# A change to a kernel

A Trainium2 kernel in Tile. Each change is traced through the code before it is run; then its result is given, and at the end why.

## The inputs

From the reference program:

~~~python
D_MODEL = 1024
BATCH = 1
SEQ = 1024
DEPTH = 1
CHUNK = 64
Q_BLOCK = 128
SB_HEAD_DIM = 64
SB_HEADS = D_MODEL // 128
SB_WIDTH = SB_HEADS * SB_HEAD_DIM
SSM_WIDTH = D_MODEL // 2
SSM_GROUP = 16
SSM_GROUPS = SSM_WIDTH // SSM_GROUP
SSM_STATE = 64
N_MEM = 256
XA_HEADS = 4
XA_HEAD_DIM = D_MODEL // XA_HEADS
D_FF = 11 * D_MODEL // 4
CONV_WIDTH = 3
RMS_EPS = 1e-6
IN_WIDTH = 3 * SB_WIDTH + SSM_WIDTH + 2 * D_MODEL
kernel_name = "hybrid_stickbreak_s5_memxattn_convffn"
_drawn_inputs = setup_inputs
def setup_inputs(seed: int = 0) -> dict:
    key = jax.random.key(seed)
    ks = jax.random.split(key, 32)
    L, D, G, P, C = DEPTH, D_MODEL, SSM_GROUPS, SSM_STATE, SSM_GROUP
    gain = lambda k: 1.0 + _normal(k, (L, D), 0.05)
    return {
        "x": _normal(ks[0], (BATCH, SEQ, D), 1.0),
        "mem": _normal(ks[1], (BATCH, N_MEM, D), 1.0),
        "norm_mix_pre": gain(ks[2]),
        "norm_mix_post": gain(ks[3]),
        "w_in": _normal(ks[4], (L, D, IN_WIDTH), D ** -0.5),
        "b_gate": _normal(ks[5], (L, 2 * D), 0.01),
        "ssm_a_re": -0.5 + _normal(ks[6], (L, G, P), 0.01),
        "ssm_a_im": jnp.pi * jnp.arange(P, dtype=jnp.float32)[None, None, :] + _normal(ks[7], (L, G, P), 0.01),
        "ssm_log_dt": jax.random.uniform(ks[8], (L, G), jnp.float32, math.log(1e-3), math.log(1e-1)),
        "ssm_b_re": _normal(ks[9], (L, G, P, C), (2 * C) ** -0.5),
        "ssm_b_im": _normal(ks[10], (L, G, P, C), (2 * C) ** -0.5),
        "ssm_c_re": _normal(ks[11], (L, G, C, P), (2 * P) ** -0.5),
        "ssm_c_im": _normal(ks[12], (L, G, C, P), (2 * P) ** -0.5),
        "ssm_d": _normal(ks[13], (L, SSM_WIDTH), 1.0),
        "ssm_w_glu": _normal(ks[14], (L, SSM_WIDTH, SSM_WIDTH), SSM_WIDTH ** -0.5),
        "ssm_b_glu": _normal(ks[15], (L, SSM_WIDTH), 0.01),
        "w_branch_attn": _normal(ks[16], (L, SB_WIDTH, D), SB_WIDTH ** -0.5),
        "w_branch_ssm": _normal(ks[17], (L, SSM_WIDTH, D), SSM_WIDTH ** -0.5),
        "w_out": _normal(ks[18], (L, D, D), D ** -0.5),
        "norm_xa_pre": gain(ks[19]),
        "norm_xa_post": gain(ks[20]),
        "norm_mem": gain(ks[21]),
        "xa_wq": _normal(ks[22], (L, D, D), D ** -0.5),
        "xa_wk": _normal(ks[23], (L, D, D), D ** -0.5),
        "xa_wv": _normal(ks[24], (L, D, D), D ** -0.5),
        "xa_wo": _normal(ks[25], (L, D, D), D ** -0.5),
        "norm_ffn_pre": gain(ks[26]),
        "norm_ffn_post": gain(ks[27]),
        "ffn_w_up": _normal(ks[28], (L, D, 2 * D_FF), D ** -0.5),
        "ffn_conv_w": _normal(ks[29], (L, CONV_WIDTH, 2 * D_FF), CONV_WIDTH ** -0.5),
        "ffn_conv_b": _normal(ks[30], (L, 2 * D_FF), 0.01),
        "ffn_w_down": _normal(ks[31], (L, D_FF, D), D_FF ** -0.5),
    }
def setup_inputs(seed=0):
    import zlib
    import numpy as np
    out = dict(_drawn_inputs(seed))
    spreads = {}
    factors = {'b_gate': 8.0,
     'ssm_a_re': 64.0,
     'ssm_b_re': 3.708,
     'ssm_b_im': 3.676,
     'ssm_c_re': 3.647,
     'ssm_c_im': 3.682,
     'ssm_b_glu': 33.472,
     'ffn_conv_b': 7.978}
    for name, (base, spread) in spreads.items():
        noise = np.random.default_rng([zlib.crc32(name.encode()), seed]).standard_normal(out[name].shape)
        drawn = base * np.exp(spread * noise) if base else spread * noise
        out[name] = __import__('jax').numpy.asarray(drawn.astype(out[name].dtype))
    for name, factor in factors.items():
        out[name] = (out[name] * factor).astype(out[name].dtype)
    return out
~~~

## The kernel

This version passes the check below. Parts that the changes do not touch are left out, as marked.

~~~python
# ... lines 1 to 3 stand in the diff
import concourse.tile as tile
from concourse import mybir
from concourse.masks import make_identity
from concourse._compat import with_exitstack
F32 = mybir.dt.float32
F32R = mybir.dt.float32r
BF16 = mybir.dt.bfloat16
AF = mybir.ActivationFunctionType
ALU = mybir.AluOpType
AX = mybir.AxisListType
PSUM = bass.MemoryType.PSUM
DRAM = bass.MemoryType.DRAM
P = 128
S = 1024
D = 1024
KT = D // P
NF = 22
EPS = 1e-6
NEG = -1e30
WS = 2
LEAD = 5
AHEAD = 8
EARLY_SSM = (10, 12, 14)
EARLY_ATT = ((15, 1), (3, 5), (7, 13), (2, 4, 6))
TWO_PI = 2.0 * math.pi
PI_CLAMP = 3.1415925
MAGIC = 12582912.0
CW1 = 6.28125
CW2 = 0.0019350051879882812
CW3 = TWO_PI - CW1 - CW2
def bc(ap, axis, shape):
    return ap.unsqueeze(axis).to_broadcast(shape)
@with_exitstack
def kernel_body(ctx: ExitStack, tc: tile.TileContext, a: dict, out: bass.AP, dbg=None):
    nc = tc.nc
    V, G, C, T = nc.vector, nc.gpsimd, nc.scalar, nc.tensor
    dma = nc.sync.dma_start
    const = ctx.enter_context(tc.tile_pool(name="const", bufs=1, side="left"))
    wpool = ctx.enter_context(tc.tile_pool(name="wpool", bufs=6, side="left"))
    dpool = ctx.enter_context(tc.tile_pool(name="dpool", bufs=1, space=DRAM))
    ha = ctx.enter_context(tc.tile_pool(name="ha", bufs=4, side="left"))
# ... lines 45 to 50 stand in the diff
    x1_d = dpool.tile([KT, P, D], F32, name="x1_d")
    x2_d = dpool.tile([KT, P, D], F32, name="x2_d")
    sd = [dpool.tile([7, P, 512], F32, name=f"sd{q}") for q in range(NF // 2)]
    td = [dpool.tile([4, P, 512], F32, name=f"td{q}") for q in range(NF // 2)]
    ident = const.tile([P, P], F32, name="ident")
    make_identity(nc, ident)
    identb = const.tile([P, P], BF16, name="identb")
    V.tensor_copy(identb, ident)
    maskb = const.tile([P, P], BF16, name="maskb")
    G.memset(maskb, 0.0)
    G.affine_select(
        out=maskb, in_=maskb, compare_op=ALU.is_gt, fill=NEG, base=0,
        pattern=[[-1, P]], channel_multiplier=1,
    )
    zcol = const.tile([P, 1], F32, name="zcol")
    G.memset(zcol, 0.0)
    mhalf = const.tile([P, 1], F32, name="mhalf")
    G.memset(mhalf, -0.5)
    bgate = const.tile([P, 16], F32, name="bgate")
    bglu = const.tile([P, 4], F32, name="bglu")
    psum = {}
    @contextmanager
    def banks(**tags):
        outer = dict(psum)
        with tc.tile_pool(name="ps_" + "_".join(tags), bufs=1, space=PSUM, reuse_waits="tile") as pool:
            psum.clear()
            psum.update({t: (pool, w, n) for t, (w, n) in tags.items()})
            yield
        psum.clear()
        psum.update(outer)
    def ps(tag):
        pool, w, n = psum[tag]
        return pool.tile([P, w], F32, tag=tag, name="ps_" + tag, bufs=n)
    def four(tag):
        if psum[tag][1] == 512:
            return [ps(tag) for _ in range(4)]
        t = [ps(tag), ps(tag)]
        return [t[0][:, :512], t[0][:, 512:], t[1][:, :512], t[1][:, 512:]]
    class Halves:
        def __init__(self, tag):
            self.tag, self.rest = tag, []
        def __call__(self):
            if not self.rest:
                t = ps(self.tag)
                self.rest = [t[:, 512:], t[:, :512]]
            return self.rest.pop()
    def f(ap):
        return ap.bitcast(F32)
    def wload(src, n=1024, lo=None):
        ws = wpool.tile([P, 1024], F32, tag="ws", name="ws", bufs=WS)
        wl = wpool.tile([P, 1024], F32R, tag="w", name="wl")
        wh = wpool.tile([P, 1024], F32R, tag="w", name="wh")
        dma(ws[:, :n], src)
        C.copy(wh[:, :n], ws[:, :n])
        if lo == "dma":
            C.mul(wl[:, :n], ws[:, :n], -1.0)
            G.dma_start(wl[:, :n], src, accum_op=ALU.add)
            return wh, wl
        (lo or V).tensor_tensor(wl[:, :n], ws[:, :n], f(wh[:, :n]), op=ALU.subtract)
        return wh, wl
    def mm3(acc, sh, sl, mh, ml, first, last):
        T.matmul(acc, sh, mh, start=first, stop=False)
        T.matmul(acc, sh, ml, start=False, stop=False)
        T.matmul(acc, sl, mh, start=False, stop=last)
    def split(dh, dl, src, lo=None):
        C.copy(dh, src)
        (lo or V).tensor_tensor(dl, src, f(dh), op=ALU.subtract)
    def projT_steps(acc, w, nk, hsl):
        wh, wl = w
        for k in range(nk):
            mh, ml = hsl(k)
            mm3(acc, wh[:, k * P:(k + 1) * P], wl[:, k * P:(k + 1) * P], mh, ml, k == 0, k == nk - 1)
            yield
    def projT(acc, w, nk, hsl):
        drain(projT_steps(acc, w, nk, hsl))
    def projN_steps(acc, chunks, stat, lo=None, order=None, have=None):
        have = {} if have is None else have
        order = order or range(len(chunks))
        for c in order:
            if c not in have:
                have[c] = wload(chunks[c], lo=lo)
            wh, wl = have[c]
            for k2 in range(2):
                k = 2 * c + k2
                for i in range(len(acc)):
                    sh, sl = stat(i, k)
                    mm3(acc[i], sh, sl, wh[:, k2 * 512:(k2 + 1) * 512], wl[:, k2 * 512:(k2 + 1) * 512],
                        c == order[0] and k2 == 0, c == order[-1] and k2 == 1)
                    yield
    def projN(acc, chunks, stat, lo=None):
        for _ in projN_steps(acc, chunks, stat, lo):
            pass
        return acc
    class Fill:
        def __init__(self, steps, count, slots):
            self.steps, self.rate, self.due = steps, count / slots, 0.0
        def __call__(self, slots=1):
            self.due += self.rate * slots
            while self.due >= 1.0:
                self.due -= 1.0
                next(self.steps, None)
    def pump(steps, n=1):
        for _ in range(n):
            next(steps, None)
    def drain(steps):
        for _ in steps:
            pass
# ... lines 158 to 165 left out
        G.tensor_tensor(o, r, mhalf, op=ALU.pow)
# ... lines 167 to 169 left out
        C.activation(xn, xt, AF.Square, accum_out=ss[:, 0:1])
        r = rstd_of(pool, ss)
        V.scalar_tensor_tensor(xn, xt, r, gain, op0=ALU.mult, op1=ALU.mult)
# ... lines 173 to 186 left out
    def h_hi(k, sl):
        return hT[0][k // 4][:, k % 4, sl]
    def h_lo(k, sl):
        return hT[1][k // 4][:, k % 4, sl]
    ra = ExitStack()
    ra.enter_context(banks(m=(512, 4), f=(512, 4)))
    pa = ra.enter_context(tc.tile_pool(name="pa", bufs=1, side="right"))
    r0 = ExitStack()
    p0 = r0.enter_context(tc.tile_pool(name="p0", bufs=1, side="right", reuse_waits="tile"))
# ... lines 196 to 204 left out
    def v_quad(qd, lo=None):
        acc = four("f")
# ... lines 207 to 213 left out
    drain(v_quad(0))
    def gate_early(gi, pool, tag, bufs, lo=G):
        w = wload(a["w_in_T"][8 + gi], lo=lo)
        for h in range(2):
            sl = slice(h * 512, (h + 1) * 512)
            acc = ps("f")
            yield from projT_steps(acc, w, KT, lambda k, sl=sl: (h_hi(k, sl), h_lo(k, sl)))
            gt = pool.tile([P, 512], F32, tag=tag, name="glog", bufs=bufs)
            C.activation(gt, acc, AF.Identity, bias=bgate[:, gi:gi + 1])
            dma(g_d[gi][:, sl], gt)
    U = [pa.tile([P, 8, 8, 16], F32, tag="uy", name=f"U{i}", bufs=4) for i in range(4)]
    def u_half(uh):
        acc = projN(four("mf"[uh]), [a["w_in_N"][1, c] for c in range(4)],
                    lambda i, k: (h_hi(k, slice(4 * uh + i, S, 8)), h_lo(k, slice(4 * uh + i, S, 8))))
# ... lines 228 to 233 left out
    pq = rp.enter_context(tc.tile_pool(name="pq", bufs=1, side="right", reuse_waits="tile"))
# ... lines 235 to 250 left out
    G.tensor_tensor(dt, ec, ldt, op=ALU.pow)
    V.tensor_tensor(xr, a_re, dt, op=ALU.mult)
    V.tensor_scalar(xr8, xr, 8.0, None, op0=ALU.mult)
    G.tensor_tensor(mag, ec, xr, op=ALU.pow)
    G.tensor_tensor(rho, ec, xr8, op=ALU.pow)
# ... lines 256 to 261 left out
    V.tensor_scalar(nq, nq, MAGIC, None, op0=ALU.add)
# ... lines 263 to 292 left out
    V.tensor_tensor(den, a_re, a_re, op=ALU.mult)
    V.tensor_tensor(t32, a_im, a_im, op=ALU.mult)
    V.tensor_tensor(den, den, t32, op=ALU.add)
    V.reciprocal(inv, den)
    V.tensor_tensor(cr, nr, a_re, op=ALU.mult)
    V.tensor_tensor(t32, ni, a_im, op=ALU.mult)
    V.tensor_tensor(cr, cr, t32, op=ALU.add)
    V.tensor_tensor(cr, cr, inv, op=ALU.mult)
    V.tensor_tensor(ci, ni, a_re, op=ALU.mult)
    V.tensor_tensor(t32, nr, a_im, op=ALU.mult)
    V.tensor_tensor(ci, ci, t32, op=ALU.subtract)
    V.tensor_tensor(ci, ci, inv, op=ALU.mult)
# ... lines 305 to 313 left out
    V.tensor_scalar(tx2, b2, sg, None, op0=ALU.mult)
    V.tensor_tensor(X, b1, crb, op=ALU.mult)
    V.tensor_tensor(tx, tx2, cib, op=ALU.mult)
    V.tensor_tensor(X, X, tx, op=ALU.add)
    V.tensor_tensor(Xs, tx2, crb, op=ALU.mult)
    V.tensor_tensor(tx, b1, cib, op=ALU.mult)
    V.tensor_tensor(Xs, Xs, tx, op=ALU.subtract)
# ... lines 321 to 374 left out
    def ssm_front(o, q, fill):
# ... lines 376 to 385 left out
        C.copy(E1, ev)
        C.copy(E2[:, :, 0, :], ev[:, :, 1, :])
# ... lines 388 to 394 left out
        V.tensor_tensor(F1, prb, y1b, op=ALU.mult)
        G.tensor_tensor(tq1, pib, y2b, op=ALU.mult)
        V.tensor_tensor(F1, F1, tq1, op=ALU.add)
        V.tensor_tensor(F2, prb, y2b, op=ALU.mult)
        G.tensor_tensor(tq2, pib, y1b, op=ALU.mult)
        G.tensor_tensor(F2, F2, tq2, op=ALU.subtract)
        fill(2)
        u_ps = ps("m")
        for j in range(4):
            T.transpose(u_ps[:, j * P:(j + 1) * P], U[o][:, 4 * q + j].rearrange("p m c -> p (m c)"), ident)
        Ug = pb.tile([P, 4, P], F32, tag="Ug", name="Ug", bufs=2)
        C.copy(Ug, u_ps.rearrange("p (g j) -> p g j", g=4))
        fill(2)
        b_ps, bs_ps = ps("m"), ps("m")
        for j in range(4):
            T.matmul(b_ps[:, j * P:(j + 1) * P], E1[:, j].rearrange("p h n -> p (h n)"), Ug[:, j],
                     start=True, stop=True)
            T.matmul(bs_ps[:, j * P:(j + 1) * P], E2[:, j].rearrange("p h n -> p (h n)"), Ug[:, j],
# ... lines 413 to 419 left out
        G.tensor_tensor(bp, bp, bt, op=ALU.add)
        r = pb.tile(s3, F32, tag="r", name="r")
        for j in range(4):
            V.tensor_tensor_scan(r[:, j], rho[:, g0 + 4 * q + j:g0 + 4 * q + j + 1].to_broadcast([P, P]),
                                 bp[:, j], 0.0, op0=ALU.mult, op1=ALU.add)
        rc = pb.tile(s3, F32, tag="rc", name="rc", bufs=2)
        rsn = pb.tile(s3, F32, tag="rsn", name="rsn", bufs=2)
        G.memset(rc[:, :, 0:1], 0.0)
        G.memset(rsn[:, :, 0:1], 0.0)
        V.tensor_tensor(rc[:, :, 1:P], r[:, :, 0:P - 1], cq[:, :, 0:P - 1], op=ALU.mult)
        G.tensor_tensor(rsn[:, :, 1:P], r[:, :, 0:P - 1], sq[:, :, 0:P - 1], op=ALU.mult)
        return Ug, rc, rsn, F1, F2
    def ssm_back(o, q, fill, Ug, rc, rsn, F1, F2):
        Tt, y8 = octets[o][3:]
        y_ps = ps("m")
        for j in range(4):
            yo = y_ps[:, j * P:(j + 1) * P]
            T.matmul(yo, Ug[:, j], Tt[:, :, 4 * q + j, :], start=True, stop=False)
            T.matmul(yo, rc[:, j], F1[:, j].rearrange("p m c -> p (m c)"), start=False, stop=False)
            T.matmul(yo, rsn[:, j], F2[:, j].rearrange("p m c -> p (m c)"), start=False, stop=True)
            fill()
        C.activation(y8[:, :, 4 * q:4 * q + 4, :].rearrange("p t g c -> p g t c"),
                     y_ps.rearrange("p (g t c) -> p g t c", g=4, t=8), AF.Gelu_apprx_tanh)
        if q == 0:
            return
        yT.append(pa.tile([P, S], F32, tag="uy", name=f"yT{o}", bufs=4))
        yv = yT[o].rearrange("p (j t) -> p t j", t=8)
        for h in range(2):
            yt_ps = ps("m")
            for t in range(4):
                T.transpose(yt_ps[:, t * P:(t + 1) * P], y8[:, 4 * h + t].rearrange("p g c -> p (g c)"), ident)
            C.copy(yv[:, 4 * h:4 * h + 4, :], yt_ps.rearrange("p (t j) -> p t j", t=4))
    def ssm_fill():
        yield from v_quad(1, lo=V)
        for gi in EARLY_SSM:
            yield from gate_early(gi, pa, "vt", 1, lo=V)
    steps = ssm_fill()
    fill = Fill(steps, 32 + 16 * len(EARLY_SSM), 66)
    pend = []
    for n in range(8):
        if n % 2 == 0:
            ssm_setup(n // 2)
        pend.append((n // 2, n % 2, fill, *ssm_front(n // 2, n % 2, fill)))
        if len(pend) == 2:
            ssm_back(*pend.pop(0))
    ssm_back(*pend.pop(0))
    drain(steps)
    rs.close()
    rg = ExitStack()
    pg = rg.enter_context(tc.tile_pool(name="pg", bufs=1, side="right", reuse_waits="tile"))
    yh = [pg.tile([P, S], F32R, name=f"yh{i}") for i in range(4)]
    yl = [pg.tile([P, S], F32R, name=f"yl{i}") for i in range(4)]
    for i in range(4):
        split(yh[i], yl[i], yT[i])
    for m in range(4):
        w = wload(a["w_glu_T"][m], 512)
        og = pg.tile([P, S], F32, tag="og", name="og", bufs=2)
        for h in range(2):
            sl = slice(h * 512, (h + 1) * 512)
            acc = ps("f")
            projT(acc, w, 4, lambda k: (yh[k][:, sl], yl[k][:, sl]))
            C.activation(og[:, sl], acc, AF.Sigmoid, bias=bglu[:, m:m + 1])
            G.tensor_tensor(og[:, sl], og[:, sl], yT[m][:, sl], op=ALU.mult)
        dma(os_d[m], og)
# ... lines 484 to 609 stand in the diff
    pm = rm.enter_context(tc.tile_pool(name="pm", bufs=1, side="right", reuse_waits="tile"))
    mg = [pm.tile([P, S], F32, name=f"mg{i}") for i in range(KT)]
    rc_ = ExitStack()
    pc = rc_.enter_context(tc.tile_pool(name="pc", bufs=2, side="right", reuse_waits="tile"))
    gates, branch = {}, {}
    early = EARLY_SSM + sum(EARLY_ATT, ())
    def gate(br, d):
        gi = (8 if br == 0 else 0) + d
        if gi in early:
            gates[br, d] = gt = pc.tile([P, S], F32, tag="gt", name="gt", bufs=3)
            dma(gt, g_d[gi])
            C.activation(gt, gt, AF.Sigmoid)
            return
        w = wload(a["w_in_T"][8 + gi])
        gates[br, d] = gt = pc.tile([P, S], F32, tag="gt", name="gt", bufs=3)
        for h in range(2):
            sl = slice(h * 512, (h + 1) * 512)
            acc = ps("f")
            projT(acc, w, KT, lambda k: (h_hi(k, sl), h_lo(k, sl)))
            C.activation(gt[:, sl], acc, AF.Sigmoid, bias=bgate[:, gi:gi + 1])
    def branch_in(br):
        oh, ol = [], []
# ... lines 632 to 637 stand in the diff
            oh.append(th)
            ol.append(tl)
        branch[br] = oh, ol
    def merge(br, d):
        oh, ol = branch[br]
        w = wload(a[("w_bs_T", "w_ba_T")[br]][d], 512)
        gt = gates[br, d]
        for h in range(2):
            sl = slice(h * 512, (h + 1) * 512)
            acc = ps("f")
            projT(acc, w, 4, lambda k: (oh[k][:, sl], ol[k][:, sl]))
            if br == 0:
                V.tensor_tensor(mg[d][:, sl], acc, gt[:, sl], op=ALU.mult)
            else:
                V.tensor_tensor(gt[:, sl], acc, gt[:, sl], op=ALU.mult)
                G.tensor_tensor(mg[d][:, sl], mg[d][:, sl], gt[:, sl], op=ALU.add)
    memT = pc.tile([P, 2, KT, 256], F32R, name="memT", bufs=1)
    def mem_norm():
        gme = gain_row(pc, "g_mem")
        for t in range(2):
            xt = pc.tile([P, D], F32, tag="o32", name="xm")
            dma(xt, a["mem"][t * P:(t + 1) * P, :])
            xn = pc.tile([P, D], F32, tag="o32", name="xmn")
            norm_T(pc, "t", xt, xn, gme,
                   lambda kk: (memT[:, 0, 4 * kk:4 * kk + 4, t * P:(t + 1) * P],
                               memT[:, 1, 4 * kk:4 * kk + 4, t * P:(t + 1) * P]))
    def mem_k(m):
        w = wload(a["xa_wk_T"][m])
        acc = ps("t")[:, :256]
        projT(acc, w, KT, lambda k: (memT[:, 0, k, :], memT[:, 1, k, :]))
        kt32 = pc.tile([P, 512], F32, tag="kv", name="kt32")
        C.copy(kt32[:, :256], acc)
        dma(mk_d[:, m, :], kt32[:, :256])
    def mem_v(dh):
        acc = [ps("t"), ps("t")]
        for _ in projN_steps(acc, [a["xa_wv_N"][dh, c] for c in range(4)],
                             lambda i, k: (memT[:, 0, k, i * P:(i + 1) * P], memT[:, 1, k, i * P:(i + 1) * P])):
            yield
        for i in range(2):
            v32 = pc.tile([P, 512], F32, tag="kv", name="mv32")
            C.copy(v32, acc[i])
            dma(mv_d[:, i, dh * 512:(dh + 1) * 512], v32)
    gate(0, 0)
    branch_in(0)
    mem_norm()
    gate(0, 1)
    for br in range(2):
        for d in range(KT):
            if d + 2 < KT:
                gate(br, d + 2)
            elif br == 0:
                gate(1, d + 2 - KT)
            merge(br, d)
            if br == 0:
                mem_k(d)
            else:
                if d % 4 == 0:
                    vs = mem_v(d // 4)
                pump(vs, 4 if d % 4 < 3 else 99)
        if br == 0:
            branch_in(1)
    rc_.close()
    hb = ctx.enter_context(tc.tile_pool(name="hb", bufs=4, side="left", reuse_waits="tile"))
    mT = []
    for h in range(2):
        mh = hb.tile([P, KT, 512], F32R, tag="hb", name=f"mh{h}")
        ml = hb.tile([P, KT, 512], F32R, tag="hb", name=f"ml{h}")
        for d in range(KT):
            split(mh[:, d], ml[:, d], mg[d][:, h * 512:(h + 1) * 512])
        mT.append((mh, ml))
    rm.close()
    rps = ExitStack()
    rps.enter_context(banks(m=(512, 6), t=(512, 2)))
    class OutProj:
        def __init__(self, pool, h, oT_, wname, xres, gpost, gpre, xout, put):
            self.__dict__.update(locals())
            self.xn = {}
            self.ys = [pool.tile([P, D], F32, tag="y", name="y", bufs=4) for _ in range(4)]
            self.ss = [pool.tile([P, 2], F32, tag="ss2", name="ss2", bufs=8) for _ in range(4)]
        def steps(self, dh, acc, tiles=range(4), lo=G, order=None, have=None):
            tiles = list(tiles)
            yield from projN_steps(acc, [a[self.wname][dh, c] for c in range(4)],
                                   lambda i, k: (self.oT_[0][:, k, tiles[i] * P:(tiles[i] + 1) * P],
                                                 self.oT_[1][:, k, tiles[i] * P:(tiles[i] + 1) * P]),
                                   lo=lo, order=order, have=have)
            for n, i in enumerate(tiles):
# ... lines 724 to 726 left out
        def mm(self, dh, acc, tiles=range(4), lo=G):
            drain(self.steps(dh, acc, tiles, lo))
# ... lines 729 to 750 left out
    p5 = r5.enter_context(tc.tile_pool(name="p5", bufs=1, side="right", reuse_waits="tile"))
# ... lines 752 to 754 left out
    def mix_out(h):
        def put(i, kk, tp):
            split(*(d[:, 4 * kk:4 * kk + 4, i * P:(i + 1) * P] for d in h2[h]), tp)
# ... lines 758 to 767 left out
        for dst, src in ((mk, mk_d), (mv, mv_d)):
# ... lines 769 to 778 left out
    for _ in range(7):
        pump(fin)
        pump(st, 3)
    drain(st)
    drain(fin)
    st = m1.steps(1, four("m"))
    for _ in range(4):
        pump(st, 6)
        pump(ml)
    drain(st)
# ... lines 789 to 799 left out
    for _ in range(6):
        pump(fin)
        pump(st, 4)
    drain(fin)
    drain(st)
    r5.close()
    rps.close()
    rps.enter_context(banks(m=(512, 4), a=(512, 3), t=(512, 1)))
    r6 = ExitStack()
    p6 = r6.enter_context(tc.tile_pool(name="p6", bufs=1, side="right", reuse_waits="tile"))
# ... lines 810 to 812 left out
    p6a = r6a.enter_context(tc.tile_pool(name="p6a", bufs=1, side="right", reuse_waits="tile"))
    have, yu, su, lows, again = {}, {}, {}, {}, [0]
    def wo_chunk(x):
# ... lines 816 to 823 left out
        ws = wpool.tile([P, 1024], F32, tag="ws", name="ws", bufs=WS)
        wl = wpool.tile([P, 1024], F32R, tag="w", name="wl")
        wh = wpool.tile([P, 1024], F32R, tag="w", name="wh")
# ... lines 827 to 830 left out
    def unit(u, tag, plan):
        yu[u] = [p6.tile([P, D], F32, tag="y", name="y", bufs=4) for _ in range(2)]
        su[u] = [p6.tile([P, 2], F32, tag="ss2", name="ss2", bufs=8) for _ in range(2)]
        seq = [(dh, c) for dh, *chunks in plan for c in chunks]
        for n, (dh, c) in enumerate(seq):
# ... lines 836 to 842 left out
            wh, wl = have[dh, c]
# ... lines 844 to 856 left out
        dh, acc = out_of[u]
        ysl = yu[u][i][:, dh * 512:(dh + 1) * 512]
        C.activation(ysl, acc[i], AF.Square, accum_out=su[u][i][:, dh:dh + 1])
# ... lines 860 to 867 left out
        V.scalar_tensor_tensor(y, y, r, xr, op0=ALU.mult, op1=ALU.add)
# ... lines 869 to 871 left out
        C.activation(xr, y, AF.Square, accum_out=ss[:, 0:1])
        yield
        r = rstd_of(p6, ss)
        V.scalar_tensor_tensor(xr, y, r, gfp, op0=ALU.mult, op1=ALU.mult)
# ... lines 876 to 888 left out
        V.reduce_max(mx, sc, axis=AX.X)
# ... lines 890 to 895 left out
        V.tensor_tensor(pt, pt, bc(sm, 2, s3), op=ALU.mult)
# ... lines 897 to 917 left out
    pend = []
    steps = iter(())
    for n, (h, hd, tp) in enumerate((h, hd, tp) for h in range(2) for hd in range(4) for tp in range(2)):
        if n % 4 == 0:
            drain(steps)
            steps = xa_q(*ahead[n]) if n in ahead else unit(0, "m", ((0, 0, 1, 2, 3), (1, 0, 1, 2, 3)))
            fill = Fill(steps, 32, 16)
# ... lines 925 to 929 left out
    drain(steps)
    r6a.close()
    rps.close()
    rps.enter_context(banks(p=(512, 6), t=(512, 2)))
    p6b = r6.enter_context(tc.tile_pool(name="p6b", bufs=1, side="right", reuse_waits="tile"))
# ... lines 935 to 949 left out
    def hi(name, u, src):
        C.copy(hl(name, u)[0], src)
    def low(name, u, src):
        h_, l_ = hl(name, u)
        V.tensor_tensor(l_, src, f(h_), op=ALU.subtract)
# ... lines 955 to 967 left out
        V.tensor_tensor(t3, r11, tp0, op=ALU.subtract)
        tp1 = flip(u, i, 1)
        V.tensor_tensor(r, tp1, r, op=ALU.add)
        V.tensor_tensor(t, r, r11, op=ALU.subtract)
# ... lines 972 to 977 left out
        V.tensor_tensor(s4, f(ah), t, op=ALU.subtract)
        low("S2", u, t)
        yield
        V.tensor_tensor(s4, s4, f(al), op=ALU.add)
# ... lines 982 to 993 left out
    by_hand.enter_context(tc.manual_schedule(engines={mybir.EngineType.PE}))
    def both(u):
        gs = [rows(u, 0), rows(u, 1)]
        for _ in range(4):
            for g in gs:
                pump(g)
    def paced(st, *work):
        for n, go in work:
            pump(st, n)
            go()
        drain(st)
    BACK, ON = (1, 1, 2, 3, 0), (0, 0, 1, 2, 3)
    paced(unit(1, "p", (BACK, ON)), (1, lambda: both(0)), (13, lambda: drain(turn(0, 0))), (4, lambda: drain(turn(0, 1))))
# ... lines 1007 to 1009 left out
    paced(unit(2, "p", (BACK, ON)), (1, lambda: both(1)), (13, lambda: drain(turn(1, 0))), (4, lambda: drain(turn(1, 1))))
    operand(ha, "ha", "S4")
    class Pair:
        def __init__(self, p):
            self.p, self.t = p, {}
            self.wv = None
        def load_g(self):
            self.wg = wpool.tile([P, 1024], F32, tag="ws", name="wg", bufs=WS)
# ... lines 1018 to 1024 left out
        def add(self, name, x, y):
# ... lines 1026 to 1047 left out
        def operand(self, prod):
# ... lines 1049 to 1059 left out
            if prod == 5:
                src = self.add("1", self.wv[:, lo_], self.wg[:, lo_])
            elif prod == 6:
                src = self.add("2", self.wv[:, hi_], self.t["1"])
            elif prod == 7:
                src = self.add("3", self.wv[:, hi_], self.wv[:, lo_])
            else:
                if self.p == 0:
                    t2 = f(ops[0, 6])
                    src = self.add("4", self.add("4a", self.wg[:, hi_], t2[:, 0]), t2[:, 1])
                else:
                    src = self.add("4", self.wg[:, hi_], self.t["2"])
# ... lines 1072 to 1089 left out
    def product(p, prod, cols=FULL):
# ... lines 1091 to 1094 left out
        acc = whole[:, cols]
        alone = prod in (1, 2, 5) or (p, prod) == (0, 4)
        for k in range(4):
            ks = slice(k * P, (k + 1) * P)
            T.matmul(acc, bm[:, 0, ks], q[:, 0, k, cols], start=alone and k == 0, stop=False,
                     skip_group_check=True)
# ... lines 1101 to 1106 left out
        src = acc.rearrange("p (c t) -> p c t", t=P)
# ... lines 1108 to 1122 left out
    drain(turn(2, 0))
    pump(st, 4)
    drain(turn(2, 1))
# ... lines 1126 to 1130 left out
    drain(pairs[0].first(1, 2))
    pump(st, 4)
    drain(pairs[0].first(5, 6))
# ... lines 1134 to 1136 left out
    drain(st)
    uu = ha.tile([P, 4, S], F32, tag="ha", name="uu")
    tail = ExitStack()
    tail.enter_context(tc.manual_schedule(engines={mybir.EngineType.Activation, mybir.EngineType.DVE}))
# ... lines 1141 to 1150 left out
    drain(last37)
# ... lines 1152 to 1154 left out
    drain(g0)
    product(0, 3, PART[0])
    drain(g1)
    product(0, 7, PART[0])
    drain(turn(3, 0))
# ... lines 1160 to 1170 left out
    drain(st)
# ... lines 1172 to 1174 left out
        V.tensor_tensor(block(0, right, b), block(0, right, b), block(1, right, b), op=ALU.add)
# ... lines 1176 to 1178 left out
    p7 = r7.enter_context(tc.tile_pool(name="p7", bufs=1, side="right", reuse_waits="tile"))
# ... lines 1180 to 1198 left out
        C.activation(c, place(p, right), AF.Identity, bias=cw[:, 3, n:n + 1], scale=cw[:, 2, n:n + 1])
# ... lines 1200 to 1207 left out
        V.tensor_tensor(g, g, conv.pop((p, 1)), op=ALU.mult)
    def keep(dst, x, y, op):
        t = p7.tile([P, 512], F32, tag="st", name="st", bufs=5)
        V.tensor_tensor(t, x, y, op=op)
        dma(dst, t)
        return t
    def down_left(q, part):
# ... lines 1215 to 1222 left out
        else:
            s2 = keep(sd[q][5], st_.pop(q), g0[:, h0], ALU.subtract)
# ... lines 1225 to 1274 left out
    def load2():
        prod, q = steps2[len(raws)]
        n = len(raws)
        raw = (p7.tile([P, 2, 512], F32, tag="wv", name="raw") if n == 2 else
               wpool.tile([P, 2, 512], F32, tag="ws" if n < 2 else "w", name="raw", bufs=WS if n < 2 else 6))
# ... lines 1280 to 1284 left out
    def ring_add():
        if len(ring) < 6:
            pool, tag = ((ha, "ha"), (hb, "hb"))[len(ring) in (2, 3, 5)]
            ring.append(pool.tile([P, 2, 2, 2, 512], F32R, tag=tag, name="dn"))
# ... lines 1289 to 1297 left out
        for _ in range(2):
            if len(raws) < min(len(steps2), i + AHEAD + 4, 10 if i < 4 else 999):
                load2()
        for _ in range(2):
# ... lines 1302 to 1321 left out
    rps.enter_context(banks(d=(512, 8)))
    bank_b = [ps("d") for _ in range(4)]
    bank_a = [ps("d") for _ in range(4)]
    for _ in range(6):
# ... lines 1326 to 1339 left out
        for sl in ((slice(0, D),) if t < KT - 1 else (h0, h1)):
# ... lines 1341 to 1353 left out
    i2, t0 = 0, None
    for prod in (2, 1, 5, 6, 3, 7):
        acc = bank_b if prod in (2, 5, 3) else bank_a
        for k in range(NF // 2):
# ... lines 1358 to 1368 left out
            elif i2 == 4:
# ... lines 1370 to 1372 left out
                p8 = r8.enter_context(tc.tile_pool(name="p8", bufs=1, side="right", reuse_waits="tile"))
# ... lines 1374 to 1390 left out
        if prod == 3:
            t0 = tail0()
    drain(t0)
# ... lines 1394 to 1421 left out
    for dst, src in (("g_mix_pre", "norm_mix_pre"), ("g_mix_post", "norm_mix_post"), ("g_xa_pre", "norm_xa_pre"),
                     ("g_xa_post", "norm_xa_post"), ("g_mem", "norm_mem"), ("g_ffn_pre", "norm_ffn_pre"),
                     ("g_ffn_post", "norm_ffn_post")):
        o[dst] = i[src]
    w = i["w_in"]
    o["w_in_T"] = _tile_T(cat([w[:, 0:1024], w[:, 2048:4096]], 1))
# ... lines 1428 to 1463 left out
~~~

## The check

Each version is built for the chip and then run in the instruction-level simulator with its race detector on. The run must end, and the outputs must be finite and agree with the reference within bounds. A version can fail by a data race, a semaphore race, a deadlock, NaN or inf, wrong values, a read of memory that it has not written, or a refusal by the build. The simulator fills memory that was never written with NaN and refuses most reads of bytes that still belong to an earlier tile. Tile gives a tile its slot at its first write; tiles of one tag take their slots in the order in which the code first writes them, while other ready work may be reordered; a deadlock over slots is found when the kernel is built.

## Change 1, to the kernel above

~~~diff
--- before.py
+++ after.py
@@ -1,3 +1,4 @@
+import heapq
 import math
 from contextlib import ExitStack, contextmanager
 import concourse.bass as bass
@@ -45,6 +46,7 @@
     v_d = dpool.tile([S, 512], F32, name="v_d")
     os_d = dpool.tile([4, P, S], F32, name="os_d")
     oa_d = dpool.tile([4, P, S], F32, name="oa_d")
+    ol_d = dpool.tile([4, P, S], F32, name="ol_d")
     g_d = dpool.tile([16, P, S], F32, name="g_d")
     mk_d = dpool.tile([P, KT, 256], F32, name="mk_d")
     mv_d = dpool.tile([P, 2, D], F32, name="mv_d")
@@ -484,126 +486,208 @@
     rg.close()
     ra.close()
     rb = ExitStack()
-    rb.enter_context(banks(z=(512, 3), w=(512, 2), o=(512, 1), f=(512, 2)))
+    rb.enter_context(banks(z=(512, 2), w=(512, 2), o=(512, 2), f=(512, 2)))
     pat = rb.enter_context(tc.tile_pool(name="pat", bufs=2, side="right", reuse_waits="tile"))
-    qk, vo, half = {}, {}, [None]
-    def qk_proj(pp):
-        Q = [pat.tile([P, S], F32R, tag=f"q{i}", name=f"q{i}") for i in range(2)]
-        K = [pat.tile([P, S], F32R, tag=f"k{i}", name=f"k{i}") for i in range(2)]
-        kl = [pat.tile([P, S], F32R, tag=f"kl{i}", name=f"kl{i}") for i in range(2)]
-        qk[pp] = Q, K, kl
-        for idx, hi, scale in ((4 + pp, K, 1.0), (pp, Q, 0.125)):
-            w = wload(a["w_in_T"][idx])
-            for h in range(2):
-                sl = slice(h * 512, (h + 1) * 512)
-                acc = ps("f")
-                yield from projT_steps(acc, w, KT, lambda k, sl=sl: (h_hi(k, sl), h_lo(k, sl)))
-                ql = None if hi is K else pat.tile([P, 512], F32R, tag="ql", name="ql", bufs=1)
+    rb.enter_context(tc.manual_schedule(engines={mybir.EngineType.PE, mybir.EngineType.Activation,
+                                                 mybir.EngineType.DVE, mybir.EngineType.Pool}))
+    LEAD_Z, LAG_W, STEP = 20.0, 5.0, 0.70
+    events = []
+    def at(t, go):
+        heapq.heappush(events, (t, len(seen), go))
+        seen.append(t)
+    seen = []
+    def all_events():
+        while events:
+            t, _, go = heapq.heappop(events)
+            go(t)
+    class Job:
+        def __init__(self, idx, start, out):
+            self.idx, self.start, self.out = idx, start, out
+        def load(self, t):
+            self.ws = wpool.tile([P, 1024], F32, tag="ws", name="ws", bufs=WS)
+            dma(self.ws, a["w_in_T"][self.idx])
+        def high(self, t):
+            self.wh = wpool.tile([P, 1024], F32R, tag="w", name="wh")
+            C.copy(self.wh, self.ws)
+        def low(self, t):
+            self.wl = wpool.tile([P, 1024], F32R, tag="w", name="wl")
+            V.tensor_tensor(self.wl, self.ws, f(self.wh), op=ALU.subtract)
+        def step(self, t, h, k):
+            sl = slice(h * 512, (h + 1) * 512)
+            if h == 0 and k == 0:
+                self.start()
+            if k == 0:
+                self.acc = ps("f")
+            mm3(self.acc, self.wh[:, k * P:(k + 1) * P], self.wl[:, k * P:(k + 1) * P], h_hi(k, sl), h_lo(k, sl),
+                k == 0, k == KT - 1)
+            if k == KT - 1:
+                self.out(t + STEP + 0.2, h, sl, self.acc)
+    qk, vo, half = {}, {}, {}
+    def qk_tiles(pp):
+        qk[pp] = [[pat.tile([P, S], F32R, tag=f"{n}{i}", name=f"{n}{i}") for i in range(2)] for n in ("q", "k", "kl")]
+    def qk_out(pp, key, scale):
+        def out(t, h, sl, acc):
+            Q, K, kl = qk[pp]
+            hi = K if key else Q
+            def parts(t):
+                ql = None if key else pat.tile([P, 512], F32R, tag="ql", name="ql", bufs=1)
                 for i in range(2):
                     ln, xl = slice(64 * i, 64 * i + 64), slice(64 - 64 * i, 128 - 64 * i)
-                    lo = kl[i][:, sl] if hi is K else ql
+                    lo = kl[i][:, sl] if key else ql
                     C.mul(hi[i][ln, sl], acc[ln], scale)
                     V.scalar_tensor_tensor(lo[ln], acc[ln], scale, f(hi[i][ln, sl]),
                                            op0=ALU.mult, op1=ALU.subtract)
-                    if hi is K:
+                    if key:
                         dma(f(hi[i][xl, sl]), f(hi[i][ln, sl]))
                         dma(f(lo[xl]), f(lo[ln]))
                     else:
                         dma(f(hi[i][xl, sl]), f(lo[ln]))
-    def att_values(pp):
-        v32 = pat.tile([P, KT, P], F32, tag="v32", name="v32", bufs=1)
-        dma(v32, v_d[:, pp * P:(pp + 1) * P].rearrange("(k p) c -> p k c", p=P))
-        vs = []
-        for hd in range(2):
-            vv = pat.tile([P, KT, P], F32R, tag="vv", name="vv")
-            m_, x_ = slice(64 * hd, 64 * hd + 64), slice(64 - 64 * hd, 128 - 64 * hd)
-            src = v32[:, :, 64 * hd:64 * hd + 64]
-            C.copy(vv[:, :, m_], src)
-            G.tensor_tensor(vv[:, :, x_], src, f(vv[:, :, m_]), op=ALU.subtract)
-            vs.append(vv)
-        vo[pp] = vs
-    def att_weights(pp, hd, c, fill):
+            at(t, parts)
+        return out
+    def gate_out(gi):
+        def out(t, h, sl, acc):
+            def put(t):
+                gt = pat.tile([P, 512], F32, tag="glog", name="glog", bufs=2)
+                C.activation(gt, acc, AF.Identity, bias=bgate[:, gi:gi + 1])
+                dma(g_d[gi][:, sl], gt)
+            at(t, put)
+        return out
+    def values(pp, hd):
+        m_, x_ = slice(64 * hd, 64 * hd + 64), slice(64 - 64 * hd, 128 - 64 * hd)
+        def load(t):
+            vo[pp, hd] = vv = pat.tile([P, KT, P], F32R, tag="vv", name="vv")
+            dma(f(vv[:, :, x_]), v_d[:, pp * P + 64 * hd:pp * P + 64 * hd + 64].rearrange("(k p) c -> p k c", p=P))
+        def high(t):
+            vv = vo[pp, hd]
+            C.copy(vv[:, :, m_], f(vv[:, :, x_]))
+        def low(t):
+            vv = vo[pp, hd]
+            V.tensor_tensor(vv[:, :, x_], f(vv[:, :, x_]), f(vv[:, :, m_]), op=ALU.subtract)
+        return load, high, low
+    rows_of = {}
+    def scores(t, n, c, j, n0, n1):
+        (pp, hd), qi = divmod(n, 2), 2 * c + j
         Q, K, kl = qk[pp]
-        ww = []
-        for qi in (2 * c, 2 * c + 1):
-            nk = (qi + 1) * P
-            qs = slice(qi * P, (qi + 1) * P)
-            s1 = pat.tile([P, S], F32, tag="s1", name="s1", bufs=4)
-            s2 = pat.tile([P, S], F32, tag="s2", name="s2", bufs=2)
-            for n0 in range(0, nk, 512):
-                n1 = min(nk, n0 + 512)
-                diag = n1 == nk
-                z = ps("z")[:, :n1 - n0]
-                T.matmul(z, Q[hd][:, qs], K[hd][:, n0:n1], start=True, stop=False, skip_group_check=True)
-                T.matmul(z, Q[hd][:, qs], kl[hd][:, n0:n1], start=False, stop=not diag, skip_group_check=True)
-                if diag:
-                    T.matmul(z[:, n1 - n0 - P:], identb, maskb, start=False, stop=True, skip_group_check=True)
-                C.activation(s2[:, n0:n1], z, AF.Sigmoid, scale=-1.0)
-                C.activation(s1[:, n0:n1], z, AF.Sigmoid)
-                fill()
-            V.tensor_tensor_scan(s2[:, :nk][:, ::-1], s2[:, :nk][:, ::-1], zcol.to_broadcast([P, nk]), 1.0,
-                                 op0=ALU.mult, op1=ALU.add)
-            G.tensor_tensor(s1[:, 0:nk - 1], s1[:, 0:nk - 1], s2[:, 1:nk], op=ALU.mult)
-            ww.append(s1)
-        return ww
-    def att_apply(pp, hd, c, ww, fill):
-        vv = vo[pp][hd]
-        lanes = slice(64 * hd, 64 * hd + 64)
-        xl = slice(64 - 64 * hd, 128 - 64 * hd)
-        o_ps = ps("o")
-        pend_w = []
-        def weigh(kp, wth, wtl):
-            for kt in (2 * kp, 2 * kp + 1):
-                q0 = P if kt == 2 * c + 1 else 0
-                for wt in (wth, wtl):
-                    T.matmul(o_ps[:, q0:256], vv[:, kt], wt[:, (kt % 2) * 256 + q0:(kt % 2) * 256 + 256],
-                             start=(kt == 0 and wt is wth), stop=(kt == 2 * c + 1 and wt is wtl),
-                             skip_group_check=True)
-        for kp in range(c + 1):
-            w_ps = ps("w")
-            for kt in (2 * kp, 2 * kp + 1):
-                for j in range(2):
-                    if kt <= 2 * c + j:
-                        T.transpose(w_ps[:, (kt % 2) * 256 + j * P:(kt % 2) * 256 + (j + 1) * P],
-                                    ww[j][:, kt * P:(kt + 1) * P], ident)
-            wth = pat.tile([P, 512], F32R, tag="wth", name="wth", bufs=3)
-            wtl = pat.tile([P, 512], F32R, tag="wtl", name="wtl", bufs=3)
-            for sl in ((slice(0, 512),) if kp < c else (slice(0, 256), slice(384, 512))):
-                split(wth[:, sl], wtl[:, sl], w_ps[:, sl])
-            fill()
-            if kp > 0:
-                weigh(kp - 1, *pend_w.pop(0))
-            pend_w.append((wth, wtl))
-        fill()
-        weigh(c, *pend_w.pop(0))
-        if c % 2 == 0:
-            half[0] = [pat.tile([P, 512], F32, tag=t, name=t, bufs=2) for t in ("oT", "ox")]
-        oT, ox = half[0]
-        cs_ = slice((c % 2) * 256, (c % 2 + 1) * 256)
-        C.copy(oT[lanes, cs_], o_ps[lanes, 0:256])
-        V.tensor_copy(ox[xl, cs_], o_ps[xl, 0:256])
-        if c % 2:
-            dma(ox[lanes, :], ox[xl, :])
-            G.tensor_tensor(oT[lanes, :], oT[lanes, :], ox[lanes, :], op=ALU.add)
-            dma(oa_d[pp][lanes, (c // 2) * 512:(c // 2 + 1) * 512], oT[lanes, :])
-    def att_fill(pp):
-        if pp < 3:
-            yield from qk_proj(pp + 1)
-        for gi in EARLY_ATT[pp]:
-            yield from gate_early(gi, pat, "glog", 2)
-    steps = qk_proj(0)
-    pend = []
+        nk = (qi + 1) * P
+        diag = n1 == nk
+        qs = slice(qi * P, (qi + 1) * P)
+        z = ps("z")[:, :n1 - n0]
+        T.matmul(z, Q[hd][:, qs], K[hd][:, n0:n1], start=True, stop=False, skip_group_check=True)
+        T.matmul(z, Q[hd][:, qs], kl[hd][:, n0:n1], start=False, stop=not diag, skip_group_check=True)
+        if diag:
+            T.matmul(z[:, n1 - n0 - P:], identb, maskb, start=False, stop=True, skip_group_check=True)
+        w = (n1 - n0) / 512.0
+        def sig(t):
+            if diag:
+                rows_of[n, c, j] = (pat.tile([P, (2 * c + 2) * P], F32, tag=f"s1{c}", name="s1", bufs=2),
+                                    pat.tile([P, S], F32, tag="s2", name="s2", bufs=3))
+            s1, s2 = rows_of[n, c, j]
+            C.activation(s2[:, n0:n1], z, AF.Sigmoid, scale=-1.0)
+            C.activation(s1[:, n0:n1], z, AF.Sigmoid)
+        def scan(t):
+            s2 = rows_of[n, c, j][1]
+            V.tensor_tensor_scan(s2[:, n0:n1][:, ::-1], s2[:, n0:n1][:, ::-1], zcol.to_broadcast([P, n1 - n0]),
+                                 1.0 if diag else s2[:, n1:n1 + 1], op0=ALU.mult, op1=ALU.add)
+        def rest(t):
+            s1, s2 = rows_of[n, c, j]
+            e = n1 - 1 if diag else n1
+            G.tensor_tensor(s1[:, n0:e], s1[:, n0:e], s2[:, n0 + 1:e + 1], op=ALU.mult)
+        t += 0.5 * w + 0.4
+        at(t, sig)
+        at(t + 0.7 * w + 0.2, scan)
+        at(t + 2.2 * w + 0.5, rest)
+    weights_of = {}
+    def transposes(t, n, c, kp):
+        w_ps = ps("w")
+        for kt in (2 * kp, 2 * kp + 1):
+            for j in range(2):
+                if kt <= 2 * c + j:
+                    T.transpose(w_ps[:, (kt % 2) * 256 + j * P:(kt % 2) * 256 + (j + 1) * P],
+                                rows_of[n, c, j][0][:, kt * P:(kt + 1) * P], ident)
+        sls = (slice(0, 512),) if kp < c else (slice(0, 256), slice(384, 512))
+        def high(t):
+            weights_of[n, c, kp] = wth, wtl = [pat.tile([P, 512], F32R, tag=x, name=x, bufs=3) for x in ("wth", "wtl")]
+            for sl in sls:
+                C.copy(wth[:, sl], w_ps[:, sl])
+        def low(t):
+            wth, wtl = weights_of[n, c, kp]
+            for sl in sls:
+                V.tensor_tensor(wtl[:, sl], w_ps[:, sl], f(wth[:, sl]), op=ALU.subtract)
+        at(t + 0.7, high)
+        at(t + 1.4, low)
+    def weigh(t, n, c, kp):
+        pp, hd = divmod(n, 2)
+        if kp == 0:
+            half[n, c] = ps("o")
+        o_ps, vv = half[n, c], vo[pp, hd]
+        for kt in (2 * kp, 2 * kp + 1):
+            q0 = P if kt == 2 * c + 1 else 0
+            for wt in weights_of[n, c, kp]:
+                T.matmul(o_ps[:, q0:256], vv[:, kt], wt[:, (kt % 2) * 256 + q0:(kt % 2) * 256 + 256],
+                         start=(kt == 0 and wt is weights_of[n, c, kp][0]),
+                         stop=(kt == 2 * c + 1 and wt is weights_of[n, c, kp][1]), skip_group_check=True)
+        if kp < c:
+            return
+        def put(t):
+            if c % 2 == 0:
+                half[n] = pat.tile([P, 512], F32, tag="oT", name="oT", bufs=2)
+            oT = half[n]
+            C.copy(oT[:, (c % 2) * 256:(c % 2 + 1) * 256], o_ps[:, :256])
+            if c % 2:
+                lanes, xl = slice(64 * hd, 64 * hd + 64), slice(64 - 64 * hd, 128 - 64 * hd)
+                cols = slice((c // 2) * 512, (c // 2 + 1) * 512)
+                dma(oa_d[pp][lanes, cols], oT[lanes])
+                dma(ol_d[pp][lanes, cols], oT[xl])
+        at(t + 0.9, put)
+    groups = []
+    nz = nt = 0
+    for n in range(8):
+        for c in range(4):
+            for j in range(2):
+                nk = (2 * c + j + 1) * P
+                for n0 in ((512, 0) if nk > 512 else (0,)):
+                    n1 = min(nk, n0 + 512)
+                    groups.append((nz * 8 / 3 - LEAD_Z, scores, (n, c, j, n0, n1), 0.5 * (n1 - n0) / 512 + 0.1))
+                    nz += 1
+            for kp in range(c + 1):
+                groups.append((nt * 3.2, transposes, (n, c, kp), 0.45))
+                groups.append((nt * 3.2 + LAG_W, weigh, (n, c, kp), 0.5))
+                nt += 1
+    groups.sort(key=lambda g: g[0])
+    jobs, fills = [], []
     for pp in range(4):
-        drain(steps)
-        steps = att_fill(pp)
-        fill = Fill(steps, 32 * (pp < 3) + 16 * len(EARLY_ATT[pp]), 52)
-        att_values(pp)
-        for n in range(8):
-            pend.append((pp, n // 4, n % 4, att_weights(pp, n // 4, n % 4, fill)))
-            if len(pend) == 2:
-                att_apply(*pend.pop(0), fill)
-    att_apply(*pend.pop(0), fill)
-    drain(steps)
+        jobs.append([Job(4 + pp, lambda pp=pp: qk_tiles(pp), qk_out(pp, True, 1.0)),
+                     Job(pp, lambda: None, qk_out(pp, False, 0.125))])
+        jobs += [[Job(8 + gi, lambda: None, gate_out(gi))] for gi in EARLY_ATT[pp - 1]] if pp else []
+    jobs += [[Job(8 + gi, lambda: None, gate_out(gi))] for gi in EARLY_ATT[3]]
+    for k, js in enumerate(jobs):
+        seq = [(j, h) for h in range(2) for j in js] if k == 0 else [(j, h) for j in js for h in range(2)]
+        fills += [(j, h, k) for j, h in seq for k in range(KT)]
+    t, nf, begun = 0.0, 0, {}
+    def fill(upto):
+        nonlocal t, nf
+        while nf < min(upto, len(fills)):
+            job, h, k = fills[nf]
+            begun.setdefault(job, t)
+            at(t, lambda t, job=job, h=h, k=k: job.step(t, h, k))
+            t += STEP
+            nf += 1
+    fill(16)
+    for g, (_, go, args, took) in enumerate(groups):
+        at(t, lambda t, go=go, args=args: go(t, *args))
+        if go is weigh and args[1] == 0:
+            begun.setdefault(args[0], t)
+        t += took
+        fill(16 + 4 * (g + 1) if g < 4 else 32 + round((len(fills) - 32) * (g - 3) / (len(groups) - 4)))
+    fill(len(fills))
+    for job, t0 in begun.items():
+        if isinstance(job, Job):
+            for dt_, go in ((-14.0, job.load), (-5.0, job.high), (-3.8, job.low)):
+                at(t0 + dt_, go)
+        else:
+            for dt_, go in zip((-12.0, -5.0, -3.8), values(*divmod(job, 2))):
+                at(t0 + dt_, go)
+    all_events()
     rb.close()
     rm = ExitStack()
     rm.enter_context(banks(f=(512, 6), t=(512, 2)))
@@ -632,6 +716,10 @@
         for i in range(4):
             o32 = pc.tile([P, S], F32, tag="o32", name="o32")
             dma(o32, (os_d, oa_d)[br][i])
+            if br:
+                ox = pc.tile([P, S], F32, tag="o32", name="ox")
+                dma(ox, ol_d[i])
+                V.tensor_tensor(o32, o32, ox, op=ALU.add)
             th = pc.tile([P, S], F32R, tag=f"oh{i}", name="oh", bufs=1)
             tl = pc.tile([P, S], F32R, tag=f"ol{i}", name="ol", bufs=1)
             split(th, tl, o32)
~~~

### Trace

1. Hunks in order.
- Import of `heapq`.
- New DRAM tile `ol_d` `[4, P, S]`.
- Banks become z 2, w 2, o 2, f 2, eight in all. A `manual_schedule` covers PE, Activation, DVE and Pool. The attention generators are replaced by an event heap (`at`, `all_events`), `Job`, `qk_out`, `gate_out`, `values`, `scores`, `transposes` and `weigh`.
- Tags in `pat`: q/k/kl, ql (1), glog (2), vv (2), s1{c} (2), s2 (3), wth/wtl (3), oT (2).
- `branch_in(1)` now adds `ol_d[i]` through a second `o32` tile.

2. Heap mechanics. Entries are `(t, len(seen), go)`, and `seen` grows by one on each call, so ties never compare functions. `seen = []` is bound before the first `at`. Program order is therefore the order of times, and an event may push a later one. `go(t)` emits the instructions, so an event popped first stands first in the code.

3. Counts. The jobs are 8 for q/k and 9 gates, 17 × 16 = 272 fills. Each n has 12 score pieces (4 rows with one piece, 4 with two), 96 in all. There are 10 `transposes` and 10 `weigh` per n, 80 each. That gives 256 groups. The names and indices agree.

4. `ol_d`. At c = 1 and 3, `dma(ol_d[pp][lanes, cols], oT[xl])` writes 64 rows × 512 columns. With hd 0 and 1, and c 1 and 3, all 128 rows and 1024 columns of each pp are covered. `oT` holds both lane halves of `o_ps[:, :256]` for both c parities. `V.tensor_tensor(o32, o32, ox)` sums in SBUF, equal shapes, and is legal. Rows 64 to 127 of `o_ps` for hd 0 hold the low part of `vv`, and its sum belongs to rows 0 to 63, which is where the DMA places it. The bytes are written before they are read.

5. Scan split. For qi = 4 the pieces are 512:640 (diag, initial 1.0) and then 0:512 with initial `s2[:, 512:513]`, which the first scan has finished as its last reversed element. The first `rest` covers 512:639 with s2 513:640, the second 0:512 with s2 1:513. For qi = 7 these are 512:1023 and 0:512. The times differ by at least the 0.6 charged to the first piece, and both scans stand in order on DVE. s1 for c = 3 is 1024 wide, and for c = 0 it is 256 wide with nk at most 256. The suspicion of a wrong suffix product ends here.

6. `values`. For n = 0 the three events come 12, 5 and 3.8 before its first `weigh`: load into the x_ half, copy to m_, subtract into x_. The load is the first write, and v_d was written earlier by `v_quad`. The high copy reads only DMA-written columns. All of `vv` is written before `weigh`.

7. Later projections. Scores for n = 2 start at nz = 24, nominal key 24·8/3 − 20 = 44. Before it stand 24 scores, 14 transposes (keys up to 41.6) and 13 weighs (up to 43.4), so g is about 51. `fill` has then reached about 32 + 240·47/252 = 77, past 64, where pp = 1 ends. Its last `parts` lies well before that group. A middle trip is ordered.

8. First trip of the projections. For k == 0 the sequence is K h0, Q h0, K h1, Q h1. `fill(16)` starts at t = 0.0 and puts step i at 0.7·i. K h0 ends with i = 7 at 4.9, and Q h0 ends with i = 15 at 10.5. After the loop t = 16 · 0.7 = 11.2.

9. When does Q get written? In `step`, the last k calls `self.out(t + STEP + 0.2, h, sl, self.acc)`. `out` does only `at(t, parts)`. For K h0 that is 4.9 + 0.9 = 5.8. For Q h0 it is 10.5 + 0.9 = 11.4. `parts` contains the sole writes of Q: `C.mul(hi[i][ln, sl], acc[ln], scale)` and `dma(f(hi[i][xl, sl]), f(lo[ln]))`.

10. When is Q first read? `groups` sorted by key begins with nz = 0, key −20: `scores(0, 0, 0, 0, 128)`. The loop does `at(t, ...)` with t = 11.2 before any further fill. `scores` itself, not a delayed inner event, emits `T.matmul(z, Q[hd][:, qs], K[hd][:, n0:n1], ...)` with Q[0][:, 0:128].

11. Does anything put the read behind the write? The heap pops 11.2 before 11.4, a gap of 0.2 that rounding cannot reverse. The next events are the group's own `sig` at 11.2 + 0.125 + 0.4 = 11.725 and the fill at 11.2 + 0.1625 = 11.3625, K h1 k = 0. So the three matmuls on z are emitted with Q[0] a tile that `qk_tiles(0)` only declared. Tile tracks dependencies through the access history, so a read with no earlier writer gets no wait on a later write; the later `parts` would be ordered behind the read instead. PE is held to code order by `manual_schedule`, so the matmul cannot move later either. Q[0] has no slot, since a slot comes with its first write.

12. Is K safe at that point? K h0 `parts` at 5.8 precedes 11.2, including its DMA copies into the other lanes. Only Q is early. The next score, g = 1, comes at 11.2 + 0.225 + 4·0.7 = 14.225, after 11.4, so only the very first group is affected, but it reads on every schedule.

13. Remaining places. Each `ps("z")` is followed by its `sig`, and z has two slots. `put` reads `o_ps` on Activation, and the new o count of 2 covers it. `high` and `low` have writers before readers through `weights_of`. The GpSimd work in `rest` uses SBUF operands only; gate and Q/K evacuations run on ScalarE or VectorE, which can read PSUM as the Trainium skill's PSUM page states.

14. Weighing. The order at 11.2 against 11.4 is arithmetic in the code and certain, and it comes first among all attention instructions. The forecast is a read of a query tile that nothing has written. The missing slot could surface as a build complaint or a slot cycle instead, but the root is the unwritten read. The other places examined do not rank above it.

Verdict before the run: it reads memory that it has not written, or goes out of bounds (chance of passing: 7 in 100).

### Result

The version read memory that it had not written, or went out of bounds.

~~~text
RuntimeError: Attempt to read data for sbuf tensor q0_2273 (id: 330) accessed memory that's uninitialized
~~~

## Trying a fix

Steps 9 to 11 found it: `q0_2273` is Q[0], read at 11.2, written at 11.4. The fifth score repeats the slip: after `fill(32)`, its Q[:, 512:640] awaits `parts` 0.2 later. An output delay below STEP mends both; 0.6 still follows the matmuls.

~~~diff
--- before.py
+++ after.py
@@ -522,5 +522,5 @@
                 k == 0, k == KT - 1)
             if k == KT - 1:
-                self.out(t + STEP + 0.2, h, sl, self.acc)
+                self.out(t + STEP - 0.1, h, sl, self.acc)
     qk, vo, half = {}, {}, {}
     def qk_tiles(pp):
~~~

Every `parts` or gate `put` now stands 0.6 after its last step, while the next group or fill comes at 0.7 or later. PE order is unchanged, and `f` and `ql` tiles are released no later in code order. Counting slots for `s1`, `s2`, `wth`, `vv` and `w` gives no cycle. What remains is a hidden race or value fault in the rewritten attention, which the first read concealed. Chance of passing: 84 in 100.

The patched version passed the check.

The pass confirms that both Q halves are now written before they are read. It does not show the fifth group's read on its own, and the patched version was not run on a chip. The patch cures: writes precede reads, with the change's interleaving kept. It moves the output event of every job 0.3 earlier, ahead of any ScalarE or VectorE work between. Delaying those two groups in the loop would also mend it.

## Why change 1 failed

The deciding rule is the code's heap order: an event's time fixes where its instructions stand in the code, and a deferred write protects only reads that are popped after it. The simulator refuses a matmul's read of bytes never written.

Before the change, `drain(steps)` emitted all of `qk_proj(0)` before the first `att_weights`, so every Q write of the first pair stood ahead of its reads.

A chip would be harmed too, because by that order the matmul multiplies whatever SBUF held (not run).

The trace in hindsight. The forecast was right. Steps 9 to 11 decided it.

Step 12 is false in "only the very first group is affected". The fifth group at 24.05 also precedes the Q h1 `parts` at 24.25; the patched version has neither fault.

Step 11 gives "11.3625" for the next fill. It is 11.2 + 0.225 = 11.425, after the read and also after the `parts` at 11.4, so that `parts` is the event that follows the read.

Step 5's "0.6 charged to the first piece" fits qi = 7, which it names last, but not qi = 4, where that piece is 128 wide and is charged 0.225; the scan order still holds there.

The message settles step 14's doubt about a build complaint or slot cycle: the run reported an uninitialized read.

To carry over. When a change turns emission order into a time-sorted heap, compare the time of each deferred write with that of every first read, for each half of a tile and not only for the first group.
